# A change to a kernel

A Trainium2 kernel in raw Bass. Each change is traced through the code before it is run; then its result is given, and at the end why.

## The inputs

From the reference program:

~~~python
D_MODEL = 1024
BATCH = 1
SEQ = 256
DEPTH = 2
N_A = DEPTH // 2
N_B = DEPTH - N_A
D_FF = 2816
LRU_WIDTH = D_MODEL
LRU_BLOCKS = 4
LRU_BW = LRU_WIDTH // LRU_BLOCKS
CONV_W = 4
LRU_C = 8.0
N_HEADS = 16
HEAD_DIM = 64
D_ATTN = N_HEADS * HEAD_DIM
Q_BLOCK = 128
EPS = 1e-6
GRID_W = 64
CTX_LEN = 256
FOUR_GROUPS = 4
FOUR_GC = D_MODEL // 8
FOUR_WIDTH = FOUR_GROUPS * FOUR_GC
NA_HEADS = 8
NA_HEAD_DIM = D_MODEL // 16
NA_WIDTH = NA_HEADS * NA_HEAD_DIM
NA_WIN_ROWS = 8
NA_WIN_COLS = 16
POOL_SIZES = (2, 4, 8, 16)
POOL_GC = D_MODEL // len(POOL_SIZES)
MLP_HIDDEN = 4 * D_MODEL
N_MOD = 6
RMS_EPS = 1e-6
N_EVEN = (DEPTH + 1) // 2
N_ODD = DEPTH // 2
_drawn_inputs = setup_inputs
def setup_inputs(seed=0):
    out = dict(first_inputs(seed))
    for name, value in second_inputs(seed + 1).items():
        if name != "x":
            out[name + "_2"] = value
    return out
def setup_inputs(seed=0):
    import zlib
    import numpy as np
    out = dict(_drawn_inputs(seed))
    spreads = {}
    factors = {'ffn1_norm': 8.0,
     'mix_norm': 4.568,
     'a_b_r': 8.0,
     'a_b_i': 8.0,
     'kv_norm': 5.112,
     'k_norm': 8.0,
     'q_norm': 8.0,
     'ffn2_norm': 8.0,
     'norm1_g_2': 7.466,
     'norm2_g_2': 14.7,
     'q_norm_g_2': 24.853,
     'k_norm_g_2': 8.0,
     'rpb_2': 64.0,
     'pool_scale_2': 28.168}
    for name, (base, spread) in spreads.items():
        noise = np.random.default_rng([zlib.crc32(name.encode()), seed]).standard_normal(out[name].shape)
        drawn = base * np.exp(spread * noise) if base else spread * noise
        out[name] = __import__('jax').numpy.asarray(drawn.astype(out[name].dtype))
    for name, factor in factors.items():
        out[name] = (out[name] * factor).astype(out[name].dtype)
    return out
~~~

## The kernel

This version passes the check below. Parts that the changes do not touch are left out, as marked.

~~~python
from contextlib import ExitStack
import numpy as np
from concourse import bass, mybir
F32 = mybir.dt.float32
F32R = mybir.dt.float32r
ALU = mybir.AluOpType
ACT = mybir.ActivationFunctionType
AX_X = mybir.AxisListType.X
P = 128
D = 1024
T = 256
NC = D // P
# ... lines 13 to 28 left out
HOME = {"ffn0": range(0, 4), "ffn1": range(4, 8), "ffn2": range(8, 13), "ffn3": range(13, 18), "mlp0": range(18, 22),
        "mlp1": range(22, 24)}
CTX_GROUPS = [[0, 1], [4, 5]]
MODS_AT = {"ffn0": [0] * 6 + [1] * 16, "ffn1": [0] * 6 + [1] * 16, "ffn2": [0] * 4 + [1, 1, 2, 1, 2, 1] + [1] * 12,
           "ffn3": [0] * 4 + [1, 1, 2, 1, 2, 1] + [1] * 12, "mlp0": [0] * 6 + [2] * 8 + [0] * 2, "mlp1": [0] * 6 + [1] * 8 + [0] * 2}
# ... lines 34 to 46 left out
PHASES = [("ffn0", 0), ("rec", 8), ("gates", 12), ("wout", 8), ("ffn1", 0),
          ("k", 8), ("v", 8), ("ffn2", 0), ("q", 8), ("wo", 8), ("ffn3", 0),
          ("k2", 4), ("f2", 4), ("q2", 4), ("v2", 4), ("four", 2), ("woe", 8), ("mlp0", 0), ("pool", 2), ("mlp1", 0)]
AT = {}
_n = 0
for _name, _count in PHASES:
    AT[_name] = _n
# ... lines 54 to 91 left out
TY = {n: NC * i for i, n in enumerate(["cond", "cond2", "negabs", "e", "den", "q", "q2", "poly", "sp4", "nsp4", "relu",
                                       "G1", "Gc", "G2", "H1", "H2", "Gp", "s", "na", "na_rest", "tok", "tok_scale", "s_third", "s_one", "brh", "bih", "kcol", "kh", "kh1", "kh2", "kh3",
                                       "ky", "ky1", "ky2", "ky3"])}
OPS = {n: i for i, n in enumerate("ffn0 mix0 y ffn1 kv ffn2 mix1 att ffn3 even mixed mlp0 pool mlp1".split())}
ACC = {n: i for i, n in enumerate("ffn0 rec gate wout ffn1 k v ffn2 q wo ffn3 k2 fq2 v2 woe mlp0 pool mlp1".split())}
RD = {n: i for i, n in enumerate("ffn0 rec gate wout ffn1 k v ffn2 wo ffn3 k2 fq2 v2 woe mlp0 pool mlp1".split())}
# ... lines 98 to 119 left out
STEPS = {"ffn0": 0, "ffn1": FFS, "ffn2": 2 * FFS, "ffn3": 3 * FFS, "mlp0": 4 * FFS, "mlp1": 4 * FFS + MLS}
class Signals:
    def __init__(self, sem):
# ... lines 123 to 136 left out
        self.acc_ready = sem("acc_ready")
        self.acc_read = sem("acc_read")
# ... lines 139 to 171 left out
        self.dve_chain = sem("dve_chain")
# ... lines 173 to 205 left out
        self.q_scaled = sem("q_scaled")
        self.q_turned = sem("q_turned")
        self.q_out = sem("q_out")
# ... lines 209 to 248 left out
        self.tok_ms = sem("tok_ms")
        self.tok_root = sem("tok_root")
        self.tok_scale = sem("tok_scale")
        self.shift_rows = sem("shift_rows")
        self.shift_copied = sem("shift_copied")
# ... lines 254 to 262 left out
def build(nc, stream, x_in, ctx_in, small, consts, late, poolmat, tab, out):
    with ExitStack() as es:
# ... lines 265 to 279 left out
        buf = [sb(f"buf{n}", 2048) for n in range(5)]
# ... lines 281 to 284 left out
        psum = es.enter_context(nc.psum_tensor("psum", [P, 8, 512], F32))
# ... lines 286 to 318 left out
        sp_slots = [buf5[:, 0:n_att], buf5[:, n_att:2 * n_att], nrm[:, 0:n_att]]
# ... lines 320 to 329 left out
        def ty(name, k=0, n=1):
            return tiny[:, TY[name] + k:TY[name] + k + n]
# ... lines 332 to 339 left out
        def half(b):
            return slice(b * 512, (b + 1) * 512)
# ... lines 342 to 347 left out
        S = Signals(sem)
# ... lines 349 to 370 left out
        def _(pool):
            gp = nc.gpsimd
            def sum_squares(n):
                m = POOL_SUMS[NORMS[n]]
                for b in range(1, 4):
# ... lines 376 to 378 left out
                    a = buf[4][:, half(0)]
                    gp.tensor_tensor(a, a, buf[4][:, half(b)], ALU.add).then_inc(S.pool_sum, 1)
# ... lines 381 to 401 left out
            for n, name in enumerate(NORMS):
                if name == "ffn0":
                    sum_groups("ffn0")
                if name == "ctx":
                    pool.wait_ge(S.acc_ready, 4 * ACC["wout"] + 4)
                    pool.dma_start(buf[3][:, :], ctx_in).then_inc(S.ctx_in, 16)
                    sum_groups("ffn1")
                if name == "woe":
                    sum_groups("ffn2")
                    sum_groups("ffn3")
                    pool.wait_ge(S.acc_ready, 4 * ACC["ffn3"] + 4)
# ... lines 413 to 422 left out
            sum_groups("mlp1")
        @block.scalar
        def _(act):
# ... lines 426 to 437 left out
            def pump_to(last):
                while nxt[0] <= min(last, UNITS - 1):
                    split_hi(nxt[0])
                    nxt[0] += 1
# ... lines 442 to 445 left out
            def x_updated(name, b):
# ... lines 447 to 449 left out
                else:
                    act.wait_ge(S.acc_read, 4 * RD[name] + b + 1)
            def square(n, src, b):
                if b == 0 and n:
                    act.wait_ge(S.ms_psum, n)
                sc.activation(buf[4][:, half(b)], src[:, half(b)], ACT.Square).then_inc(S.sq_ready, 1)
            def root(name):
                act.wait_ge(S.ms_ready, NRM[name] + 1)
                sc.activation(root_t[:, 0:T], ms[:, 0:T], ACT.Sqrt).then_inc(S.root_ready, 1)
# ... lines 459 to 480 left out
            def swiglu(name):
                c0, h0 = AT[name], STEPS[name]
                def hidden(j, ahead=0):
# ... lines 484 to 488 left out
                    pump_one(ahead)
# ... lines 490 to 514 left out
            def sqrelu(name):
                c0, h0, m = AT[name], STEPS[name], int(name == "mlp1")
# ... lines 517 to 592 left out
            for b in range(4):
                act.wait_ge(S.acc_read, 4 * RD["rec"] + b + 1)
# ... lines 595 to 622 left out
            def mult_root(b):
                act.wait_ge(S.lru_m2, b + 1)
                sc.activation(buf[4][:, half(b)], buf[4][:, half(b)], ACT.Sqrt).then_inc(S.lru_sqrt, 1)
            def gelu(b):
                act.wait_ge(S.acc_read, 4 * RD["gate"] + b + 1)
                sc.activation(buf[1][:, half(b)], buf[1][:, half(b)], ACT.Gelu_apprx_tanh).then_inc(S.gelu_done, 1)
# ... lines 629 to 680 left out
            for b in range(4):
                act.wait_ge(S.acc_ready, 4 * ACC["k"] + b + 1)
                sc.activation(buf[4][:, half(b)], psum[:, b, :], ACT.Square).then_inc(S.k_sq, 1)
            act.wait_ge(S.k_ms, 2)
            sc.activation(ty("na", n=32), ty("kh", n=32), ACT.Sqrt).then_inc(S.k_root, 1)
            pump_to(AT["ffn2"] + 3)
            for b in range(4):
                act.wait_ge(S.k_turned, b + 1)
                sc.activation(buf[1][:, half(b)], psum[:, b, :], ACT.Identity, scale=col("kg")).then_inc(S.k_out, 1)
# ... lines 690 to 696 left out
            sc.activation(root_t[:, T:2 * T], ms[:, T:2 * T], ACT.Sqrt).then_inc(S.root_ready, 1)
# ... lines 698 to 700 left out
            def q_squares(h):
                for tt in range(2):
                    act.wait_ge(S.acc_ready, 4 * ACC["q"] + 2 * h + tt + 1)
                    sc.activation(q_tok[h][tt], psum[:, 2 * h + tt, :], ACT.Square).then_inc(S.q_sq, 1)
# ... lines 705 to 710 left out
            def q_channels(h):
                for b in (2 * h, 2 * h + 1):
                    act.wait_ge(S.q_turned, b + 1)
                    sc.activation(buf[0][:, half(b)], psum[:, b, :], ACT.Identity, scale=col("qg")).then_inc(S.q_out, 1)
            sc.preload_act_table_set("natural_log_exp_and_others")
            q_squares(0)
            pump_to(AT["wo"] + 1)
            q_roots(0)
            pump_to(AT["wo"] + 3)
            act.wait_ge(S.mod_summed, HOME["ffn2"][-1] + 1)
            q_channels(0)
            def decay_abs(g):
                act.wait_ge(S.z_masked, g + 1)
# ... lines 724 to 740 stand in the diff
                z = z_slots[g % 4]
                sc.activation(z, z, ACT.Exp).then_inc(S.w_ready, 1)
            def attended_hi(g):
# ... lines 744 to 753 stand in the diff
            pump_to(ATT_PUMP[1])
            for g in range(2, NC):
                weights(g)
                if g < NC - 2:
                    decay_abs(g + 2)
                else:
                    pump_one(ATT_PUMP[g])
                attended_hi(g)
                if g < NC - 2:
                    decay_rest(g + 2)
                pump_to(ATT_PUMP[g])
# ... lines 765 to 771 left out
            for j in range(4):
                act.wait_ge(S.acc_ready, 4 * ACC["k2"] + j + 1)
                sc.activation(buf[4][:, half(j)], psum[:, 4 + j, :], ACT.Square).then_inc(S.k2_sq, 1)
            pump_to(AT["q2"] + 3)
            act.wait_ge(S.k2_ms, 1)
            sc.activation(ty("na", n=32), ty("kh", n=32), ACT.Sqrt).then_inc(S.k2_root, 1)
            pump_to(AT["v2"] + 1)
            for m in range(4):
                act.wait_ge(S.k2_turned, m + 1)
                sc.activation(buf[1][:, half(m)], psum[:, 4 + m, :], ACT.Identity, scale=col("kg2")).then_inc(S.k2_out, 1)
            pump_to(AT["v2"] + 2)
            for tt in range(2):
                act.wait_ge(S.acc_ready, 4 * ACC["fq2"] + tt + 1)
                sc.activation(buf[4][:, half(tt)], psum[:, tt, :], ACT.Copy).then_inc(S.f_out, 1)
# ... lines 786 to 802 left out
            for b in range(2):
                act.wait_ge(S.acc_read, 4 * RD["fq2"] + 2 * b + 2)
                sc.activation(buf[0][:, half(b)], buf[0][:, half(2 + b)], ACT.Square).then_inc(S.q2_sq, 1)
# ... lines 806 to 808 left out
            sc.activation(ty("na", n=16), ty("kh", n=16), ACT.Sqrt).then_inc(S.q2_root, 1)
# ... lines 810 to 821 left out
            for b in range(2):
                sc.activation(buf[0][:, half(2 + b)], psum[:, 4 + b, :], ACT.Identity, scale=col("qg2")).then_inc(S.q2_out, 1)
# ... lines 824 to 841 left out
            for kt in range(2):
                act.wait_ge(S.acc_ready, 4 * ACC["v2"] + kt + 1)
                sc.activation(buf[3][:, half(kt)], psum[:, kt, :], ACT.Copy).then_inc(S.v2_out, 1)
# ... lines 845 to 856 left out
            act.wait_ge(S.acc_ready, 4 * ACC["woe"] + 1)
# ... lines 858 to 861 left out
            act.wait_ge(S.consts_in, 16)
            sc.activation(ident_r[:, :], ident, ACT.Copy).then_inc(S.ident_ready, 1)
            root("woe")
            sqrelu("mlp0")
            pump_to(AT["mlp1"] + 2)
            sc.preload_act_table_set("sqrt_and_others")
            act.wait_ge(S.mod_biased, 1)
            pump_to(AT["mlp1"] + 3)
            for b in range(4):
                mlp_hi("mlp0", "H1", b)
                if b == 0:
# ... lines 873 to 884 stand in the diff
                    mlp_hi("pool", "H2", b + 1)
                square(NRM["pool"], x_t, b)
            pump_to(AT["mlp1"] + AHEAD + 1)
            root("pool")
            sqrelu("mlp1")
            for b in range(4):
                act.wait_ge(S.acc_read, 4 * RD["mlp1"] + b + 1)
                act.dma_start(out[:, half(b)], x_t[:, half(b)]).then_inc(S.out_done, 16)
        @block.vector
        def _(dve):
            ve = nc.vector
# ... lines 896 to 947 left out
            def pump_to(last):
                while nxt[0] <= min(last, UNITS - 1):
                    split_lo(nxt[0])
                    nxt[0] += 1
# ... lines 952 to 955 left out
            def acc_ready(name, b):
                dve.wait_ge(S.acc_ready, 4 * ACC[name] + b + 1)
# ... lines 958 to 972 left out
            def update_x(name, coef=None, banks=range(4)):
                for b in banks:
                    acc_ready(name, b)
                    if coef is None or isinstance(coef, float):
                        ins = ve.scalar_tensor_tensor(x_t[:, half(b)], psum[:, b, :], coef or 1.0, x_t[:, half(b)],
# ... lines 978 to 982 left out
                    ins.then_inc(S.acc_read, 1)
# ... lines 984 to 988 left out
            def add_squares(name, b):
                dve.wait_ge(S.sq_ready, 4 * NRM[name] + b + 1)
                if b:
                    a = buf[4][:, half(0)]
                    link(ve.tensor_tensor(a, a, buf[4][:, half(b)], ALU.add))
                if b == 3:
                    ve.tensor_tensor(buf[4][:, 0:T], buf[4][:, 0:T], buf[4][:, T:2 * T], ALU.add).then_inc(S.ssq_ready, 1)
            def update_and_operand(name, op, gain, coef, t0=0):
                for b in range(5):
                    if b < 4:
                        acc_ready(name, b)
                        ve.scalar_tensor_tensor(x_t[:, half(b)], psum[:, b, :], coef, x_t[:, half(b)],
                                                ALU.mult, ALU.add).then_inc(S.acc_read, 1)
# ... lines 1002 to 1008 left out
            def update_first(name, op, gain, coef, t0=0):
                def update(b):
                    acc_ready(name, b)
                    ve.scalar_tensor_tensor(x_t[:, half(b)], psum[:, b, :], coef, x_t[:, half(b)], ALU.mult, ALU.add)\
                      .then_inc(S.acc_read, 1)
# ... lines 1014 to 1107 left out
            def sqrelu(name):
                c0, h0, m = AT[name], STEPS[name], int(name == "mlp1")
# ... lines 1110 to 1210 left out
            for b in range(4):
                acc_ready("rec", b)
                ve.tensor_tensor(pad[:, 2 * b:2 * b + 2, CONV - 1:], bank2(b), over2(rstd[:, :]), ALU.mult)\
                  .then_inc(S.acc_read, 1)
# ... lines 1215 to 1233 left out
            def mixed_in(b):
                dve.wait_ge(S.i_read, 2 * b + 2)
                ve.scalar_tensor_tensor(buf[3][:, half(b)], buf[3][:, half(b)], 1.0, buf[0][:, half(b)], ALU.add, ALU.mult)\
                  .then_inc(S.mixed_in, 1)
            def mult_square(b):
                dve.wait_ge(S.lru_decay, 2 * b + 2)
                dve.wait_ge(S.mixed_in, b + 1)
                link(ve.tensor_tensor(buf[0][:, half(b)], buf[2][:, half(b)], buf[2][:, half(b)], ALU.mult))
                ve.scalar_tensor_tensor(buf[4][:, half(b)], buf[0][:, half(b)], 1.0, buf[4][:, half(b)],
                                        ALU.add, ALU.mult).then_inc(S.lru_m2, 1)
            def read_gate(b):
                acc_ready("gate", b)
                ve.tensor_tensor(ck(buf[1])[:, 2 * b:2 * b + 2, :], bank2(4 + b), over2(rstd[:, :]), ALU.mult)\
                  .then_inc(S.acc_read, 1)
            a, hs = ck(buf[2]), ck(buf[0])
            def recur(b):
                dve.wait_ge(S.lru_sqrt, b + 1)
                link(ve.scalar_tensor_tensor(buf[3][:, half(b)], buf[3][:, half(b)], 0.5, buf[4][:, half(b)], ALU.mult, ALU.mult))
# ... lines 1252 to 1254 left out
            def y_full(b):
                dve.wait_ge(S.gelu_done, b + 1)
                ve.tensor_tensor(buf[1][:, half(b)], buf[0][:, half(b)], buf[1][:, half(b)], ALU.mult)\
# ... lines 1258 to 1316 left out
            for b in range(4):
                dve.wait_ge(S.k_sq, b + 1)
                ve.tensor_reduce(ty("kh", 8 * b, 8), by_heads(buf[4][:, half(b)]), mybir.AxisListType.X, ALU.add).then_inc(S.k_sum, 1)
# ... lines 1320 to 1327 left out
            for b in range(4):
                ve.tensor_tensor(by_heads(buf[0][:, half(b)]), by_heads(psum[:, b, :]),
                                 ty("ky", 8 * b, 8).unsqueeze(2).broadcast_to([P, 8, HD]), ALU.mult).then_inc(S.acc_read, 1)
            pump_to(AT["ffn2"] + AHEAD - 1)
            for b in range(4):
                acc_ready("v", b)
                ve.tensor_scalar(buf[2][:, half(b)], psum[:, 4 + b, :], ty("kcol", b // 2), None, ALU.mult).then_inc(S.acc_read, 1)
# ... lines 1335 to 1346 left out
            dve.wait_ge(S.ms_psum, NRM["ffn2"] + 1)
            ve.tensor_scalar(eps_ms, psum[:, 7, 0:T], EPS / D, EPS * EPS, ALU.mult, ALU.add).then_inc(S.ms_ready, 1)
            def q_sums(h):
                for tt in range(2):
                    dve.wait_ge(S.q_sq, 2 * h + tt + 1)
                    ve.tensor_reduce(ty("kh", 16 * h + 8 * tt, 8), by_heads(q_tok[h][tt]), mybir.AxisListType.X, ALU.add)\
                      .then_inc(S.q_sum, 1)
            def q_means(h):
                dve.wait_ge(S.q_sum, 2 * h + 2)
                for tt in range(2):
                    t = ty("kh", 16 * h + 8 * tt, 8)
                    ve.tensor_scalar(t, t, 1.0 / HD, ty("kcol", 2 + tt), ALU.mult, ALU.add).then_inc(S.q_ms, 1)
                dve.wait_ge(S.q_ms, 2 * h + 2)
                inverse(ty("kh", 16 * h, 16), ty("ky", 16 * h, 16))
            def q_scale(h):
                dve.wait_ge(S.q_root, h + 1)
                link(inverse_root(ty("na", 16 * h, 16), ty("ky", 16 * h, 16)))
                for tt in range(2):
                    ve.tensor_tensor(by_heads(q_tok[h][tt]), by_heads(psum[:, 2 * h + tt, :]),
                                     ty("ky", 16 * h + 8 * tt, 8).unsqueeze(2).broadcast_to([P, 8, HD]), ALU.mult)\
                      .then_inc(S.q_scaled, 1)
            q_sums(0)
            dve.wait_ge(S.q_cols, 1)
            link(ve.tensor_copy(ty("kcol", 2, 2), k_cols[:, 0:2]))
            q_means(0)
            q_scale(0)
            pump_to(AT["wo"] + 1)
            def by_head(t):
                return t.rearrange("p (h c) -> p h c", h=2)
            def mask_scores(g):
                dve.wait_ge(S.z_ready, g + 1)
                if g >= 4:
                    dve.wait_ge(S.o_ready, g - 3)
                if g == 0:
                    dve.wait_ge(S.mixer_consts_in, 16)
                ve.scalar_tensor_tensor(by_head(z_slots[g % 4]), psum[:, 6:8, 0:STICK], HD ** -0.5,
                                        stick.unsqueeze(1).broadcast_to([P, 2, STICK]), ALU.mult, ALU.add)\
                  .then_inc(S.z_masked, 1)
            def softplus(g):
                dve.wait_ge(S.l_ready, g + 1)
                d = sp_slots[g % 3]
                ve.scalar_tensor_tensor(d, z_slots[g % 4], 0.0, d, ALU.max, ALU.add).then_inc(S.sp_ready, 1)
            def weight_argument(g):
                dve.wait_ge(S.cum_ready, g + 1)
                z = by_head(z_slots[g % 4])
                ve.tensor_tensor(z[:, :, 0:T], z[:, :, 0:T], bank2(4), ALU.subtract)
                ve.tensor_tensor(z[:, :, T:STICK], z[:, :, T:STICK], bank2(5)[:, 0, :].rearrange("p (h c) -> p h c", h=2),
                                 ALU.subtract).then_inc(S.w_arg, 1)
            def attended_lo(g):
                dve.wait_ge(S.operand_hi, NC * OPS["att"] + g + 1)
                ve.tensor_tensor(u_lo(g), psum[:, 5, T:2 * T], u_hif[:, g, 0:T], ALU.subtract)\
                  .then_inc(S.operand_ready, 1)
            mask_scores(0)
# ... lines 1400 to 1412 stand in the diff
            pump_to(ATT_LO[0])
            mask_scores(4)
            for g in range(2, NC):
                if g + 1 < NC:
                    softplus(g + 1)
                weight_argument(g)
                if g + 3 < NC:
                    mask_scores(g + 3)
                if g >= 4:
                    pump_one(ATT_LO[g])
                attended_lo(g)
                pump_to(ATT_LO[g])
            pump_to(AT["ffn3"] + AHEAD - 1)
            update_and_operand("wo", "ffn3", "ffn2_1", 1.0)
# ... lines 1427 to 1441 left out
            for j in range(4):
                dve.wait_ge(S.k2_sq, j + 1)
                ve.tensor_reduce(ty("kh", 8 * j, 8), by_heads(buf[4][:, half(j)]), mybir.AxisListType.X, ALU.add).then_inc(S.k2_sum, 1)
# ... lines 1445 to 1450 left out
            for j in range(4):
                ve.tensor_tensor(by_heads(buf[4][:, half(j)]), by_heads(psum[:, 4 + j, :]),
                                 ty("ky", 8 * j, 8).unsqueeze(2).broadcast_to([P, 8, HD]), ALU.mult).then_inc(S.acc_read, 1)
            pump_to(AT["v2"] + 2)
# ... lines 1455 to 1463 left out
            for b in range(2):
                acc_ready("fq2", 2 + b)
                ve.tensor_copy(buf[0][:, half(2 + b)], psum[:, 2 + b, :]).then_inc(S.acc_read, 2)
# ... lines 1467 to 1475 left out
            for tt in range(2):
                dve.wait_ge(S.q2_sq, tt + 1)
                ve.tensor_reduce(ty("kh", 8 * tt, 8), by_heads(buf[0][:, half(tt)]), mybir.AxisListType.X, ALU.add).then_inc(S.q2_sum, 1)
# ... lines 1479 to 1486 left out
            for tt in range(2):
                q = by_heads(buf[0][:, half(2 + tt)])
# ... lines 1489 to 1508 left out
                                        -(HD ** -0.5), -BIG, ALU.add, ALU.min, ty("na", 4 * (i % 4) + 1))\
                  .then_inc(S.na_max, 1)
            def na_normalise(i):
                s, a = na_slots[i % 4], 4 * (i % 4)
                dve.wait_ge(S.na_e, i + 1)
                link(ve.reciprocal(ty("na", a + 3), ty("na", a + 2)))
                ve.tensor_scalar(s, s, ty("na", a + 3), None, ALU.mult).then_inc(S.na_p, 1)
            def na_lo(m):
                dve.wait_ge(S.operand_hi, NC * OPS["mixed"] + 4 + m + 1)
                ve.tensor_tensor(u_lo(4 + m), bank2(7)[:, m % 2, :], u_hif[:, 4 + m, 0:T],
# ... lines 1519 to 1530 stand in the diff
                if p == 1:
                    mask_table(1)
                pump_to(NA_PUMP[p - 1] if p else AT["woe"] + 3)
                if p % 2 == 0 and p:
                    na_lo(p // 2 - 1)
            na_lo(3)
            pump_to(AT["mlp0"] + AHEAD - 1)
            shift_operand(0)
            for b in range(5):
                if b < 4:
# ... lines 1541 to 1551 left out
            pump_to(AT["mlp1"] + 3)
            def add_token_squares(b):
                dve.wait_ge(S.tok_sq, b + 1)
                if b:
                    link(ve.tensor_tensor(buf[4][:, half(0)], buf[4][:, half(0)], buf[4][:, half(b)], ALU.add))
                if b == 3:
                    ve.tensor_tensor(buf[4][:, 0:T], buf[4][:, 0:T], buf[4][:, T:2 * T], ALU.add).then_inc(S.tok_ssq, 1)
            for b in range(5):
                if b < 4:
                    update_x("mlp0", lambda k: part(0, 5, k), [b])
                if b:
                    mlp_operand("pool", "H1", b - 1)
# ... lines 1564 to 1570 stand in the diff
              .then_inc(S.tok_ms, 1)
            dve.wait_ge(S.tok_ms, 1)
            inverse(tok[:, 0:2], tok_scale)
            dve.wait_ge(S.tok_root, 1)
            inverse_root(tok[:, 2:4], tok_scale).then_inc(S.tok_scale, 1)
            dve.wait_ge(S.tok_scale, 1)
            def scale_z(g):
                dve.wait_ge(S.shift_copied, g // 2 + 1)
                for qt in range(2):
                    ins = ve.scalar_tensor_tensor(ck(buf[3])[:, 2 * g + qt, :], bank2(4 + g)[:, qt, :], tok_scale[:, qt:qt + 1],
                                                  buf[1][:, g * T:(g + 1) * T], ALU.mult, ALU.add)
# ... lines 1582 to 1588 left out
            mlp_operand("mlp1", "H2", 0)
            pool_x(1)
            scale_z(3)
            mlp_operand("mlp1", "H2", 1)
            pool_x(2)
            mlp_operand("mlp1", "H2", 2)
# ... lines 1595 to 1597 left out
            mlp_operand("mlp1", "H2", 3)
            add_squares("pool", 2)
            add_squares("pool", 3)
            pump_to(AT["mlp1"] + 5)
            rms("pool")
            sqrelu("mlp1")
            modulation_in(HOME["mlp1"][-1])
            add_bias(1, 40, 48)
            update_x("mlp1", lambda k: part(1, 5, k))
        @block.tensor
        def _(pe):
# ... lines 1609 to 1611 left out
            def operand(name, k):
                pe.wait_ge(S.operand_ready, NC * OPS[name] + k + 1)
            def read(name, b):
                pe.wait_ge(S.acc_read, 4 * RD[name] + b + 1)
# ... lines 1616 to 1634 left out
            def product(dst, c, at, hi, lo, first, last, begins=None):
                w = slice((c % RING) * UNIT + at, (c % RING) * UNIT + at + P)
                ins = te.matmul(dst, w_hi[:, w], hi, start=first, stop=False, skip_group_check=True)
                done = int(begun[0] != c) if begins is None else begins
# ... lines 1639 to 1650 left out
            def by_chunk(c, op, dsts, done, w=T, shared=True, between=None):
                unit_ready(c + len(dsts) - 1)
                for k in range(NC):
                    operand(op, k)
                    hi, lo = (u_hi[:, k, 0:T], u_lo(k)) if w == T else (m_hi[:, k, 0:w], m_lo[:, k, 0:w])
                    for s in range(len(dsts)):
                        ins = product(dsts[s], c + s, k * P, hi, lo,
                                      k == 0 and (s % 2 == 0 or not shared), k == NC - 1,
                                      begins=int(k == (NC - 1 if s else 2 if between else 0)))
# ... lines 1660 to 1664 left out
            def one_k(c, i, hi, lo, b0, first, last, free=None):
                unit_ready(c, i)
                for n in range(NC):
# ... lines 1668 to 1670 left out
                    if last and n % 2:
                        ins.then_inc(S.acc_ready, 1)
                return ins
            def project(name, op, b0, free=None, hooks={}, first=0, end=NC, unit0=None):
                for k in range(first, end):
                    operand(op, k)
# ... lines 1677 to 1680 left out
            def diagonal_block(c, n, b0, t0, done, begins=None):
                if n % 2 == 0:
                    unit_ready(c)
                for kk in range(2):
                    for mo in range(2):
                        k = 2 * n + kk
                        ins = product(bank2(b0 + n)[:, mo, :], c, ((n % 2) * 4 + kk * 2 + mo) * P,
                                      u_hi[:, k, t0:t0 + T], u_lo(k, t0), kk == 0 and mo == 0, kk == 1,
                                      begins=None if begins is None else begins * (kk == 0 and mo == 0))
# ... lines 1690 to 1754 left out
            def sqrelu(name, norm, between=None):
                c0, h0, m = AT[name], STEPS[name], int(name == "mlp1")
# ... lines 1757 to 1773 left out
                def token_products(c, n, par, b, first, last, begins):
# ... lines 1775 to 1777 left out
                    if begins:
# ... lines 1779 to 1807 left out
                def turn_sums():
                    pe.wait_ge(S.ident_ready, 1)
                    for half in (sum_hi, sum_lo):
                        for n in range(NC):
                            for tt in range(2):
                                te.matmul(bank2(n // 2)[:, n % 2, tt * P:(tt + 1) * P],
                                          half[:, 2 * tt + n // 4, (n % 4) * P:(n % 4 + 1) * P], ident_r[:, :], start=False, stop=False,
# ... lines 1815 to 1836 left out
            def gate_chunk(k, done):
                unit_ready(GATE_UNITS[k])
                for n in range(NC):
                    ins = product(bank2(4 + n // 2)[:, n % 2, :], GATE_UNITS[k], n * P, u_hi[:, k, 0:T], u_lo(k),
                                  k == 0 and n % 2 == 0, k == NC - 1, begins=done * (n == 0))
                    if k == NC - 1 and n % 2:
                        ins.then_inc(S.acc_ready, 1)
# ... lines 1844 to 1850 left out
            for k in range(3):
                operand("mix0", k)
# ... lines 1853 to 1865 left out
            for n in range(NC):
                for k in (6, 7):
                    ins = product(bank2(4 + n // 2)[:, n % 2, :], GATE_UNITS[k], n * P, u_hi[:, k, 0:T], u_lo(k),
                                  False, k == NC - 1, begins=int(n == (0 if k == 6 else NC - 1)))
                if n % 2:
                    ins.then_inc(S.acc_ready, 1)
# ... lines 1872 to 1889 left out
            def project_tokens(name, b0, free, hooks):
                for k in range(NC):
                    operand("kv", k)
                    unit_ready(AT[name] + k)
                    for b in range(4):
# ... lines 1895 to 1897 left out
                        if k == NC - 1:
                            ins.then_inc(S.acc_ready, 1)
# ... lines 1900 to 1907 left out
            def turn_keys():
                for b in range(4):
                    read("k", 2 if b < 2 else 3)
                    for m in range(4):
                        chunk, tt = 2 * b + m // 2, m % 2
                        ins = te.transpose(psum[:, b, m * P:(m + 1) * P], buf[0][:, tt * D + chunk * P:tt * D + (chunk + 1) * P],
                                           ident)
                    ins.then_inc(S.k_turned, 1)
            project_tokens("k", 0, lambda b: read("ffn1", b), {2: lambda: norm_sum("ffn1"), 5: scale_columns})
            pe.wait_ge(S.k_cols_read, 1)
# ... lines 1918 to 1929 stand in the diff
            def turn_queries(h):
                for b in range(2):
                    pe.wait_ge(S.q_scaled, 2 * h + 2)
                    for m in range(4):
                        chunk, tt = 2 * b + m // 2, m % 2
                        ins = te.transpose(psum[:, 2 * h + b, m * P:(m + 1) * P], q_tok[h][tt][:, chunk * P:(chunk + 1) * P],
                                           ident)
                    ins.then_inc(S.q_turned, 1)
# ... lines 1938 to 1953 stand in the diff
                if g:
                    pe.wait_ge(S.z_masked, g)
                for h in range(2):
                    p0 = HD * h
                    te.matmul(psum[:, 6 + h, 0:T], kt_[p0:p0 + HD, g, 0:P], qt_[p0:p0 + HD, g, :], start=True, stop=True)
                for h in range(2):
                    p0 = HD * h
                    ins = te.matmul(psum[:, 6 + h, T:STICK], kt_[p0:p0 + HD, g, P:T], qt_[p0:p0 + HD, g, P:T],
                                    start=True, stop=True)
                ins.then_inc(S.z_ready, 1)
            def sums_after(g):
                pe.wait_ge(S.sp_ready, g + 1)
                if g == 0:
                    pe.wait_ge(S.mixer_consts_in, 16)
                s = sp_slots[g % 3].rearrange("p (h c) -> p h c", h=2)
                te.matmul(bank2(4), tri, s[:, :, 0:T], start=True, stop=False, skip_group_check=True)
                te.matmul(bank2(4)[:, :, P:T], ones, s[:, :, T:STICK], start=False, stop=True, skip_group_check=True)
                if g:
                    operand("att", g - 1)
                te.matmul(psum[:, 5, 0:T].rearrange("p (h c) -> p h c", h=2), tri, s[:, :, T:STICK], start=True, stop=True,
                          skip_group_check=True).then_inc(S.cum_ready, 1)
            def attend(g):
                pe.wait_ge(S.w_ready, g + 1)
                for part_, (v0, at, end) in enumerate(((0, 0, T), (D, T, STICK))):
                    for h in range(2):
                        p0, f = HD * h, (2 * g + h) * HD
                        w = z_slots[g % 4][:, h * STICK + at:h * STICK + end]
                        ins = te.matmul(psum[p0:p0 + HD, 5, T + part_ * P:2 * T], buf[2][:, v0 + f:v0 + f + HD], w,
                                        start=part_ == 0, stop=part_ == 1, skip_group_check=True)
                ins.then_inc(S.o_ready, 1)
            def out_products(k, blocks):
                c = AT["wo"] + k
                unit_ready(c)
                for n in blocks:
                    ins = product(bank2(n // 2)[:, n % 2, :], c, n * P, u_hi[:, k, 0:T], u_lo(k),
                                  k == 0 and n % 2 == 0, k == NC - 1)
# ... lines 1990 to 2011 stand in the diff
                out_products(g - 1, range(ahead))
                attend(g)
                out_products(g - 1, range(ahead, NC))
            operand("att", NC - 1)
            out_products(NC - 1, range(NC))
            swiglu("ffn3", "wo")
            pe.wait_ge(S.ctx_lo, NC)
            unit_ready(AT["k2"] + 3)
            for tt in range(2):
                for k in range(NC):
                    at = ((AT["k2"] + k // 2) % RING) * UNIT + (k % 2) * 512
                    w, t, dst = slice(at, at + 512), slice(T + tt * P, T + (tt + 1) * P), psum[:, 4 + tt, :]
                    te.matmul(dst, u_hi[:, k, t], w_hi[:, w], start=k == 0, stop=False)
                    te.matmul(dst, u_hi[:, k, t], w_lo[:, w], start=False, stop=False)
# ... lines 2026 to 2028 left out
                ins.then_inc(S.acc_ready, 1)
            for k in range(NC):
                operand("even", k)
                for tt in range(2):
                    ins = token_product(psum[:, 6 + tt, :], AT["k2"] + k // 2, (k % 2) * 512, k, tt, k == 0, k == NC - 1)
                    if k == NC - 1:
                        ins.then_inc(S.acc_ready, 1)
# ... lines 2036 to 2072 left out
            def group_product(g):
                pe.wait_ge(S.mixed_lo, g + 1)
                if g:
                    operand("mixed", g - 1)
                c = AT["four"] + g // 2
                unit_ready(c)
                product(psum[:, 7, 0:T], c, (g % 2) * P, hid_hi[:, g % 2, 0:T], hid_lo[:, g % 2, 0:T], True, True, begins=0)\
# ... lines 2080 to 2093 left out
            for k in range(NC):
# ... lines 2095 to 2097 left out
                for tt in range(2):
                    ins = token_product(psum[:, tt, :], c, (k % 2) * 512, k, tt, k == 0, k == NC - 1)
                    if k == NC - 1:
                        ins.then_inc(S.acc_ready, 1)
                if k == 5:
                    turn_keys2()
            for k in range(NC):
# ... lines 2105 to 2107 left out
                for tt in range(2):
                    ins = token_product(psum[:, 2 + tt, :], c, (k % 2) * 512, k, tt, k == 0, k == NC - 1)
                    if k == NC - 1:
                        ins.then_inc(S.acc_ready, 1)
# ... lines 2112 to 2114 left out
            for k in range(NC):
                c = AT["v2"] + k // 2
                if k % 2 == 0:
                    unit_ready(c)
                for tt in range(4):
# ... lines 2120 to 2122 left out
                    if k == NC - 1:
                        ins.then_inc(S.acc_ready, 1)
# ... lines 2125 to 2145 left out
            def na_turn(i):
                s = na_slots[i % 4]
                pe.wait_ge(S.na_p, i + 1)
                if i == 0:
                    operand("mixed", 3)
                else:
                    pe.wait_ge(S.na_tout, i)
                for kt in range(4):
                    ins = te.transpose(psum[:, 6, kt * P:(kt + 1) * P], s[:, kt * P:(kt + 1) * P], ident)
                ins.then_inc(S.na_t, 1)
            def na_attend(m):
                pe.wait_ge(S.na_tout, 4 * m + 4)
                if m:
                    operand("mixed", 4 + m - 1)
                for kt in range(4):
                    for hh in range(2):
                        p0, f = HD * hh, (2 * m + hh) * HD
                        w = pt[hh].rearrange("p (k q) -> p k q", k=4)
                        ins = te.matmul(bank2(7)[p0:p0 + HD, m % 2, :], vt[:, kt, f:f + HD], w[:, kt, :],
                                        start=kt == 0, stop=kt == 3, skip_group_check=True)
                ins.then_inc(S.na_o, 1)
            def mix_products(k, blocks):
                operand("mixed", k)
                c = AT["woe"] + k
                unit_ready(c)
                for n in blocks:
                    if k == 0 and n % 2 == 0:
                        if n < 4:
                            pe.wait_ge(S.v2_out, n // 2 + 1)
                        else:
                            read("v2", n - 3)
                    ins = product(bank2(n // 2)[:, n % 2, :], c, n * P, u_hi[:, k, 0:T], u_lo(k),
                                  k == 0 and n % 2 == 0, k == NC - 1, begins=3 if k == 0 and n == 0 else None)
                    if k == NC - 1 and n % 2:
                        ins.then_inc(S.acc_ready, 1)
# ... lines 2181 to 2200 left out
            def pool_channels(g):
                if g % 2 == 0:
                    unit_ready(AT["pool"] + g // 2)
                for kk in range(2):
                    k = 2 * g + kk
                    operand("pool", k)
# ... lines 2207 to 2220 left out
            def token_sums():
                pe.wait_ge(S.tok_ssq, 1)
                for qt in range(2):
                    ins = te.matmul(psum[:, 0, 2 * qt:2 * qt + 2], buf[4][:, qt * P:(qt + 1) * P], ones[:, 0:2], start=qt == 0, stop=True,
                                    skip_group_check=True)
                ins.then_inc(S.tok_psum, 1)
            def pool_tokens(g):
                pe.wait_ge(S.z_scaled, g + 1)
                if g == 0:
                    pe.wait_ge(S.poolmat_in, 16)
                reach = POOL_REACH[g]
                for mo in range(2):
                    for qt in range(2):
                        lo, hi = (P - reach, T) if qt else (0, P + reach)
                        ins = te.matmul(bank2(g)[:, mo, lo:hi], ck(buf[3])[:, 2 * g + qt, mo * P:(mo + 1) * P],
                                        buf[2][:, (4 * qt + g) * T + lo:(4 * qt + g) * T + hi],
                                        start=mo == 0 and qt == 0, stop=qt == 1, skip_group_check=True)
                ins.then_inc(S.acc_ready, 1)
            for g in range(4):
# ... lines 2240 to 2251 stand in the diff
def weight_stream(w):
    units = np.zeros((UNITS, P, UNIT), np.float32)
    def k_in(m):
        return m.reshape(-1, P, D)
    def n_out(m):
        return m.reshape(NC, P, -1, P).transpose(2, 1, 0, 3).reshape(-1, P, D)
    def blocks(m):
        return m.reshape(2, 2, 2, P, 2, P).transpose(0, 3, 1, 2, 4, 5).reshape(2, P, UNIT)
    def halves(m):
        return m.reshape(4, 2, P, 512).transpose(0, 2, 1, 3).reshape(4, P, UNIT)
    mods = w["w_mod_2"].reshape(2, 4, 2, P, 12, 4, P).transpose(0, 4, 1, 3, 2, 6, 5).reshape(-1, P, UNIT)
# ... lines 2263 to 2271 left out
    for m, name in enumerate(["mlp0", "mlp1"]):
# ... lines 2273 to 2280 left out
    for c, u in zip(R_UNITS + I_UNITS, [*blocks(w["a_w_r"][0]), *blocks(w["a_w_i"][0])]):
# ... lines 2282 to 2288 left out
    units[AT["pool"]:AT["pool"] + 2] = blocks(w["w_pool_2"][0])
# ... lines 2290 to 2292 left out
    units[AT["v2"]:AT["v2"] + 4] = halves(w_even[:, D + 512:])
# ... lines 2294 to 2370 left out
~~~

## The check

Each version is built for the chip and then run in the instruction-level simulator with its race detector on. The run must end, and the outputs must be finite and agree with the reference within bounds. A version can fail by a data race, a semaphore race, a deadlock, NaN or inf, wrong values, a read of memory that it has not written, or a refusal by the build. The simulator fills memory that was never written with NaN and refuses most reads of bytes that still belong to an earlier tile. The race detector takes semaphore waits and drains, with what follows from them, as order. Queue order serves between TensorE's matmuls and transposes, except in the row-tile case below; on another engine it does not order a compute instruction's write after an earlier compute instruction's read, whatever the distance. It also counts as data races, when nothing orders them, two engines on one PSUM bank and 32-partition quadrant, reads included; two matmuls from different row tiles of one tiling mode into one bank and quadrant; and two Pool instructions in which different Q7 cores both read or both write the same 16 partitions, the cores being counted from each operand's start partition. A wait on an engine's compute instruction covers its earlier compute instructions. Most reads of SBUF or PSUM bytes last written under another tensor's name are refused, padding included.

## Change 1, to the kernel above

~~~diff
--- before.py
+++ after.py
@@ -724,17 +724,21 @@
                 if g >= 3:
                     act.wait_ge(S.cum_ready, g - 2)
                 sc.activation(sp_slots[g % 3], z_slots[g % 4], ACT.Abs).then_inc(S.z_abs, 1)
-            def decay_rest(g):
+            def decay_exp(g):
                 d = sp_slots[g % 3]
                 act.wait_ge(S.z_abs, g + 1)
                 sc.activation(d, d, ACT.Exp, scale=-1.0).then_inc(S.e_ready, 1)
+            def decay_log(g):
+                d = sp_slots[g % 3]
                 act.wait_ge(S.e_ready, g + 1)
                 sc.activation(d, d, ACT.Ln, bias=1.0).then_inc(S.l_ready, 1)
+            def decay_rest(g):
+                decay_exp(g)
+                decay_log(g)
             def decay_terms(g):
                 decay_abs(g)
                 decay_rest(g)
             decay_terms(0)
-            q_squares(1)
             decay_terms(1)
             def weights(g):
                 act.wait_ge(S.w_arg, g + 1)
@@ -744,10 +748,13 @@
                 act.wait_ge(S.o_ready, g + 1)
                 sc.activation(u_hi[:, g, 0:T], psum[:, 5, T:2 * T], ACT.Copy).then_inc(S.operand_hi, 1)
             weights(0)
+            q_squares(1)
+            attended_hi(0)
+            decay_abs(2)
+            decay_exp(2)
+            weights(1)
             q_roots(1)
-            attended_hi(0)
-            decay_terms(2)
-            weights(1)
+            decay_log(2)
             attended_hi(1)
             q_channels(1)
             decay_terms(3)
@@ -873,12 +880,11 @@
                     shift_operand(1)
                 sc.activation(buf[4][:, half(b)], x_t[:, half(b)], ACT.Square).then_inc(S.tok_sq, 1)
             pump_to(AT["mlp1"] + 4)
+            act.wait_ge(S.tok_ms, 1)
+            sc.activation(ty("tok", 2, 2), ty("tok", 0, 2), ACT.Sqrt).then_inc(S.tok_root, 1)
             for h in range(2):
                 act.wait_ge(S.shift_rows, h + 1)
                 sc.activation(buf[1][:, half(h)], psum[:, 2 + h, :], ACT.Copy).then_inc(S.shift_copied, 1)
-                if h == 0:
-                    act.wait_ge(S.tok_ms, 1)
-                    sc.activation(ty("tok", 2, 2), ty("tok", 0, 2), ACT.Sqrt).then_inc(S.tok_root, 1)
             mlp_hi("pool", "H2", 0)
             for b in range(4):
                 if b < 3:
@@ -1400,13 +1406,13 @@
             mask_scores(1)
             softplus(0)
             mask_scores(2)
-            q_sums(1)
             weight_argument(0)
             softplus(1)
+            mask_scores(3)
+            q_sums(1)
+            attended_lo(0)
+            weight_argument(1)
             q_means(1)
-            attended_lo(0)
-            mask_scores(3)
-            weight_argument(1)
             q_scale(1)
             softplus(2)
             attended_lo(1)
@@ -1519,12 +1525,13 @@
                                  ALU.subtract).then_inc(S.operand_ready, 1)
             na_scores(0)
             na_scores(1)
-            for kt in range(2, 4):
-                acc_ready("v2", kt)
-                ve.tensor_copy(buf[3][:, half(kt)], psum[:, kt, :]).then_inc(S.acc_read, 2)
             for p in range(8):
                 na_normalise(2 * p)
                 na_normalise(2 * p + 1)
+                if p == 0:
+                    for kt in range(2, 4):
+                        acc_ready("v2", kt)
+                        ve.tensor_copy(buf[3][:, half(kt)], psum[:, kt, :]).then_inc(S.acc_read, 2)
                 if p < 7:
                     na_scores(2 * p + 2)
                     na_scores(2 * p + 3)
@@ -1564,7 +1571,6 @@
             shift_operand(1)
             for b in range(4):
                 add_token_squares(b)
-            pump_to(AT["mlp1"] + 4)
             tok, tok_scale = ty("tok", n=8), ty("tok_scale", n=2)
             dve.wait_ge(S.tok_psum, 1)
             ve.tensor_scalar(tok[:, 0:2], psum[:, 0, 0:4].rearrange("p (q t) -> p q t", t=2)[:, :, 0], 1.0 / D, EPS, ALU.mult, ALU.add)\
@@ -1918,12 +1924,12 @@
             project_tokens("v", 4, lambda b: None, {4: turn_keys})
             read("v", 1)
             swiglu("ffn2", "ctx", lambda: read("v", 3))
-            def q_unit(u, kks=(0, 1)):
+            def q_unit(u, kks=(0, 1), tts=(0, 1)):
                 h, c = u // 4, AT["q"] + u
                 unit_ready(c)
                 for k in (2 * (u % 4) + kk for kk in kks):
                     operand("mix1", k)
-                    for tt in range(2):
+                    for tt in tts:
                         ins = token_product(psum[:, 2 * h + tt, :], c, (k % 2) * 512, k, tt, k == 0, k == NC - 1)
                         if k == NC - 1:
                             ins.then_inc(S.acc_ready, 1)
@@ -1938,16 +1944,18 @@
             for u in range(4):
                 q_unit(u)
             norm_sum("ffn2")
-            q_unit(4)
+            q_unit(4, (0,))
             pe.wait_ge(S.ms_ready, NRM["ffn2"] + 1)
             for tt in range(2):
                 ins = te.matmul(psum[:, 7, KCOL + 2 * tt:KCOL + 2 * tt + 2], eps_ms[:, tt * P:(tt + 1) * P], ident[:, 0:2],
                                 start=tt == 0, stop=True, skip_group_check=True)
             ins.then_inc(S.q_cols, 1)
-            q_unit(5)
-            q_unit(6, (0,))
+            q_unit(4, (1,))
+            q_unit(5, (0,))
+            q_unit(5, (1,), (0,))
             turn_queries(0)
-            q_unit(6, (1,))
+            q_unit(5, (1,), (1,))
+            q_unit(6, (0,), (0,))
             qt_, kt_ = ck(buf[0]), ck(buf[1])
             def scores(g):
                 pe.wait_ge(S.q_out, 2 if g < 4 else 4)
@@ -1990,22 +1998,25 @@
                     if k == NC - 1 and n % 2:
                         ins.then_inc(S.acc_ready, 1)
             scores(0)
+            q_unit(6, (0,), (1,))
+            q_unit(6, (1,))
+            scores(1)
             q_unit(7, (0,))
-            scores(1)
-            q_unit(7, (1,))
             scores(2)
             sums_after(0)
+            q_unit(7, (1,))
             scores(3)
             attend(0)
             sums_after(1)
             out_products(0, range(4))
             attend(1)
+            out_products(0, range(4, NC))
             turn_queries(1)
-            pe.wait_ge(S.q_out, 4)
-            out_products(0, range(4, NC))
+            sums_after(2)
             scores(4)
             for g in range(2, NC):
-                sums_after(g)
+                if g > 2:
+                    sums_after(g)
                 if g + 3 < NC:
                     scores(g + 3)
                 ahead = 4 if g + 3 < NC else 6
@@ -2240,12 +2251,13 @@
                 pool_channels(g)
             pe.wait_ge(S.pool_shift_lo, 1)
             pool_shift(0)
+            token_sums()
             pool_shift(1)
-            token_sums()
             pool_shift(2)
             pool_shift(3)
-            pe.wait_ge(S.shift_copied, 2)
             for g in range(3):
+                if g == 2:
+                    pe.wait_ge(S.shift_copied, 2)
                 pool_tokens(g)
             begun[0] = AT["pool"] + 1
             sqrelu("mlp1", "pool", lambda: pool_tokens(3))
~~~

### Trace

1. Hunks in order.
 - Scalar, attention: `decay_rest` is split into `decay_exp` and `decay_log`. `q_squares(1)` moves after `weights(0)`, and `q_roots(1)` moves after `weights(1)`. Touched: `sp_slots`, `q_tok[1]`, PSUM banks 2 and 3, `q_sq`, `q_root`, `e_ready`, `l_ready`.
 - Scalar, pool: the `tok_root` Sqrt goes ahead of both shift copies.
 - Vector, attention: `mask_scores(3)`, `q_sums(1)`, `attended_lo(0)`, `weight_argument(1)` and `q_means(1)` are reordered.
 - Vector, neighbourhood attention: the `v2` copies into `buf[3]` halves 2 and 3 move behind the first two normalisations.
 - Vector, pool: one `pump_to(AT["mlp1"] + 4)` is removed.
 - Tensor, q: `q_unit` gains `tts`, and units 4 to 7 are cut up between the turns and the scores.
 - Tensor, attention: `out_products(0, range(4, NC))` moves before `turn_queries(1)`, `pe.wait_ge(S.q_out, 4)` goes, and `sums_after(2)` is hoisted.
 - Tensor, pool: `token_sums` moves earlier, and the `shift_copied` wait moves to g == 2.

2. Scalar and Vector attention orders: is there a cycle? Scalar now runs weights(0), q_squares(1), attended_hi(0), decay_abs(2), decay_exp(2), weights(1), q_roots(1), decay_log(2).
 - `q_squares(1)` needs the q count at 4, which `q_unit(7, (1,))` gives. TensorE issues that after `sums_after(0)` and before `attend(0)`. `sums_after(0)` needs `sp_ready` 1, from the early `softplus(0)`.
 - Vector `mask_scores(3)` needs `z_ready` 4. `scores(3)` needs `z_masked` 3, given by `mask_scores(2)`.
 - `q_sums(1)` needs `q_sq` 4, which needs `weights(0)`, which needs `w_arg` 1, and that is earlier on Vector.
 - `attended_lo(0)` needs `operand_hi`, then `o_ready` 1 from `attend(0)`, which needs only `w_ready` 1.
 - `weight_argument(1)` needs `cum_ready` 2. `sums_after(1)` needs `sp_ready` 2 and the att operand 0, both earlier on Vector.
 The chain moves forward as far as `attend(1)`.

3. Does the rest move forward? `attend(1)` needs `w_ready` 2, which needs `w_arg` 2. `q_means(1)`, `q_roots(1)` and `q_scale(1)` then run on Vector and Scalar alone. `softplus(2)` needs `l_ready` 3 from `decay_log(2)`, which follows `q_roots(1)`. `turn_queries(1)` needs `q_scaled` 4, and `sums_after(2)` needs `sp_ready` 3 and att operand 1. `attended_lo(1)` follows `softplus(2)` and needs `o_ready` 2, already given. `scores(4)` needs `q_out` 4 from `q_channels(1)`, which Scalar runs after `attended_hi(1)`. No cycle shows.

4. What do `out_products(0, range(4, NC))` and the h = 1 queries share? The destination is `bank2(n // 2)[:, n % 2, :]`, so n = 4, 5 write bank 2 and n = 6, 7 write bank 3, with `start` true at n = 4 and n = 6. The second half of the queries is accumulated by `psum[:, 2 * h + tt, :]` with h = 1, which is also banks 2 and 3. Their readers are:
 - Scalar `q_squares(1)`, reading `psum[:, 2 * h + tt, :]`;
 - Vector `q_scale(1)`, reading `by_heads(psum[:, 2 * h + tt, :])`;
 - Scalar `q_channels(1)`, reading `psum[:, b, :]` for b = 2, 3 after the turn.
 Before the change the order was `turn_queries(1)` (waits `q_scaled` 4), then `q_out` 4, then the products. All three reads were covered.

5. Which waits cover those reads now? Ahead of the moved products, TensorE waits in `attend(1)` for `w_ready` 2. `weights(1)` in turn waited for `w_arg` 2, from `weight_argument(1)`. On Vector the new order is `weight_argument(1)`, `q_means(1)`, `q_scale(1)`. The scale comes after the instruction that TensorE's wait reaches back to, so `w_arg` 2 does not cover it.

6. Could something inside `out_products` close it? Its printed body is `unit_ready(c)`, the `product` loop and the `acc_ready` increment. `unit_ready` concerns weight units. Part of `product` is left out, but its printed arguments carry only the destination, the unit and its offset, the operands and accumulation flags. No printed line waits for `q_scaled` there. The only such wait is `pe.wait_ge(S.q_scaled, 2 * h + 2)` in `turn_queries(1)`, which TensorE now meets after the products.

7. Could order run the other way, with the scale after the products? `q_scale(1)` waits for `q_root` 2, from `q_roots(1)` behind `weights(1)` on Scalar. None of these waits follows the moved products. So the Vector reads of banks 2 and 3 and the TensorE writes of those banks are unordered on every schedule. The Trainium skill's PSUM page names a TensorE write beside a VectorE read in one bank and quadrant as a collision that hardware does not arbitrate. The bytes are the same too, so this is a data race.

8. What of the values? With `q_scale(1)` needing several further hops, the products would likely land first, so it would scale projection output instead of queries. `turn_queries(1)` then transposes over banks 2 and 3, destroying the k = 0 wo partial sums. Also, from g = 2, `out_products(1, …)` writes banks 2 and 3 again. `scores(4)` waits for `q_out` 4 through `pe.wait_ge(S.q_out, 2 if g < 4 else 4)` and precedes it, so that later write is ordered. Wrong values would follow even without the race.

9. Split `q_unit` calls: for banks 2 and 3 each tt starts at k = 0 in unit 4. Then k = 1 (both tt), k = 2 (both), k = 3 for tt 0 and tt 1, k = 4 for tt 0 and tt 1, k = 5, 6 and 7 all occur once. Coverage is complete. The unit counting inside `token_product` is left out.

10. The `v2` copies: `na_attend(0)` reads `vt` after `na_tout` 4, behind `na_p` 4, whose normalisations run at p = 1, after the copies at p = 0. These are ordered.

11. Pool: `token_sums` writes bank 0 and needs `tok_ssq`, which does not depend on the shifts. `tok_ms` then feeds the Sqrt, and the copies follow. `pool_tokens(0)` and `(1)` write banks 0 and 1, while Scalar's shift copies read banks 2 and 3, so the wait at g == 2 precedes the first write to bank 2. The dropped `pump_to` is made up by the later `pump_to(AT["mlp1"] + 5)`; nearby lines are left out.

12. Weighing: the race at the moved `out_products(0, range(4, NC))` against `q_scale(1)` holds on every schedule. It is met during attention, before any comparison of outputs. The overwritten partial sums come second and would appear only at the end. No deadlock was found on the way there. The forecast is a data race on PSUM banks 2 and 3.

Verdict before the run: it fails with a data race (chance of passing: 2 in 100).

### Result

The version failed with a data race.

~~~text
PsumBankConflict: PSUM bank conflict (core 0): DVE READ(psum) and the earlier PE WRITE(psum) both use PSUM bank 2, partitions 0-31, and nothing orders them: the earlier instruction is PE instruction #4900 and engine DVE is only synchronized with PE instructions through #4878.
Prior Instruction I-10846 :  PE Matmult out=[dt.float32@psum_set+1280:[[4096, 128], [1, 256]]] in=[dt.float32r@u_set+256:[[8256, 128], [1, 256]], dt.float32r@w_lo_set+6784:[[8192, 128], [1, 128]]] start_tensor_calc=False stop_tensor_calc=False tile_size=(128, 128) tile_position=(0, 0) 
Current Instruction I-4946 : DVE TensorTensor wait:S[dve_chain]>=80 out=[dt.float32@buf5_set+1536:[[2072, 128], [1, 512]]] in=[dt.float32@psum_set+1024:[[4096, 128], [1, 512]], dt.float32@tiny_set+264:[[280, 128], [1, 8], [0, 64]]] op=AluOpType.mult  update:S[q_scaled]++1
~~~

## Trying a fix

Step 5 found it. The PE write at psum+1280 is block n = 5 of the moved `out_products(0, range(4, NC))`; the DVE read at psum+1024, updating `q_scaled`, is `q_scale(1)` with tt = 0. The products need `q_scaled` 4 and `q_out` 4 ahead of them.

~~~diff
--- before.py
+++ after.py
@@ -2011,8 +2011,8 @@
             out_products(0, range(4))
             attend(1)
-            out_products(0, range(4, NC))
             turn_queries(1)
             sums_after(2)
             scores(4)
+            out_products(0, range(4, NC))
             for g in range(2, NC):
                 if g > 2:
~~~

`turn_queries(1)` waits for `q_scaled` 4 and `scores(4)` for `q_out` 4, so all readers of banks 2 and 3 finish before the products, which still precede `out_products(1, ...)`. Neither `sums_after(2)` nor `scores(4)` needs the moved products, so no cycle appears. The remaining risk is a fault hidden so far in the left-out unit counting of the split `q_unit` calls, in the neighbourhood copies or in the pool part. Chance of passing: 85 in 100.

The patched version passed the check.

The pass confirms that the products conflict no more with the h = 1 queries. The patch cures the fault, though it was not run on a chip. It gives up the place of `out_products(0, range(4, NC))` ahead of `turn_queries(1)`; the hoisted `sums_after(2)` stays. Restoring `pe.wait_ge(S.q_out, 4)` after the turn, with the products behind it, is another place to mend. The other hunks passed together, none proven alone.

## Why change 1 failed

The deciding rule comes from the check and from the Trainium skill's PSUM page: two engines on one bank and quadrant need an order between them. Before the change, `turn_queries(1)` with its `q_scaled` wait and then `pe.wait_ge(S.q_out, 4)` gave that order. A chip is harmed: the page reports that colliding reads return mostly wrong data, and the code overwrites queries still in use (not run on one).

The trace in hindsight. Steps 4, 5 and 7 decided it, and they hold: the products share banks 2 and 3 with the h = 1 queries, and the wait in `attend(1)` stops short of `q_scale(1)`. In step 9 the recount gives k = 0 to 7 once for each tt.

Step 8's damage to the `wo` partial sums was not observed, because the run stopped at the race. The patched version does not have it, since those products follow the turn.

Step 6 rested partly on the unprinted bodies of `unit_ready` and `product`; the first result settles that neither orders the pair. Steps 9 and 11 left `token_product` and nearby pool lines open. The patched version's pass shows no fault there, with all hunks run together.

To carry over. When a TensorE write into a PSUM bank is moved ahead of a wait, list every access that another engine makes to that bank in the same quadrants, and check that waits still order each one before or after the write, directly or through another engine. Queue order does not keep a bank's old contents from being overwritten by TensorE's own later steps, such as a transpose: check also that nothing still needed is overwritten.
